# A change to a kernel

A Trainium2 kernel in Tile. Each change is traced through the code before it is run; then its result is given, and at the end why.

## The inputs

From the reference program:

~~~python
D_MODEL = 2048
BATCH = 1
SEQ = 256
DEPTH = 2
MEM_TOKENS = 256
EPS = 1e-6
ROPE_THETA = 10000.0
Q_BLOCK = 128
MLA_HEADS = D_MODEL // 256
QK_NOPE_DIM = 128
QK_ROPE_DIM = 64
QK_HEAD_DIM = QK_NOPE_DIM + QK_ROPE_DIM
V_HEAD_DIM = 128
Q_LORA_RANK = D_MODEL // 4
KV_LORA_RANK = D_MODEL // 8
MLA_WIDTH = MLA_HEADS * V_HEAD_DIM
CONV_WIDTH = D_MODEL // 4
CONV_K = 3
MEM_HEADS = 4
MEM_HEAD_DIM = D_MODEL // 16
MEM_WIDTH = MEM_HEADS * MEM_HEAD_DIM
MIX_WIDTH = MLA_WIDTH + CONV_WIDTH + MEM_WIDTH
IN_SPLITS = (Q_LORA_RANK, KV_LORA_RANK, QK_ROPE_DIM, CONV_WIDTH, CONV_WIDTH, CONV_WIDTH, MEM_WIDTH, MIX_WIDTH)
IN_COLS = Q_LORA_RANK + KV_LORA_RANK + QK_ROPE_DIM + 3 * CONV_WIDTH + MEM_WIDTH + MIX_WIDTH
DEPTH_2 = 1
GRID_W = 64
CTX_LEN = 256
N_MIXERS = 3
N_MOD = 6
MLP_HIDDEN = 4 * D_MODEL
NORM_EPS = 1e-6
FNET_GROUPS = 8
FNET_GROUP_DIM = D_MODEL // FNET_GROUPS
HGRN_EXPAND = 128
HGRN_HEADS = D_MODEL // HGRN_EXPAND
HGRN_DK = HGRN_EXPAND
HGRN_CHUNK = 16
def setup_inputs(seed=0):
    out = dict(first_inputs(seed))
    for name, value in second_inputs(seed + 1).items():
        if name != "x":
            out[name + "_2"] = value
    return out
def setup_inputs(seed=0):
    import zlib
    import numpy as np
    out = dict(_drawn_inputs(seed))
    spreads = {}
    factors = {'q_norm_g': 8.0, 'kv_norm_g': 8.0, 'mem_norm_g': 8.0, 'b_mod_2': 6.4, 'norm_g_2': 4.31}
    for name, (base, spread) in spreads.items():
        noise = np.random.default_rng([zlib.crc32(name.encode()), seed]).standard_normal(out[name].shape)
        drawn = base * np.exp(spread * noise) if base else spread * noise
        out[name] = __import__('jax').numpy.asarray(drawn.astype(out[name].dtype))
    for name, factor in factors.items():
        out[name] = (out[name] * factor).astype(out[name].dtype)
    return out
~~~

## The kernel

This version passes the check below.

~~~python
import math
from contextlib import ExitStack
import numpy as np
import concourse.bass as bass
import concourse.tile as tile
from concourse import mybir
from concourse.masks import make_identity
F32 = mybir.dt.float32
F32R = mybir.dt.float32r
I32 = mybir.dt.int32
AF = mybir.ActivationFunctionType
ALU = mybir.AluOpType
AX = mybir.AxisListType
P = 128
D = 2048
S = 256
KD = D // P
EPS = 1e-6
NH = 8
QD = 192
SLOTS = 23
COL_Q, COL_KV, COL_GB, COL_GC, COL_X, COL_QM, COL_G = 0, 512, 832, 1344, 1856, 2368, 2880
def inv_freq():
    f = np.float32
    return (f(1.0) / (f(10000.0) ** (np.arange(0, 64, 2, dtype=f) / f(64)))).astype(f).reshape(1, 32)
def half_turns():
    m = np.zeros((P, P), np.float32)
    for i in range(P):
        m[i + 32 if i % 64 < 32 else i - 32, i] = -1.0 if i % 64 < 32 else 1.0
    return m
def fourier_tables():
    i = np.arange(256)
    ang = 2.0 * np.pi * ((i[:, None] * i[None, :]) % 256) / 256.0
    c, s = np.cos(ang), np.sin(ang)
    a = np.concatenate([c[:, :128], s[:, :128]], axis=1)
    a[:, 128] = c[:, 128]
    return np.stack([a, c, s]).astype(np.float32)
def two_pi_parts():
    rest, parts = 2.0 * math.pi, []
    for _ in range(3):
        e = math.floor(math.log2(rest))
        q = 2.0 ** (e - 7)
        parts.append(math.floor(rest / q) * q)
        rest -= parts[-1]
    parts.append(rest)
    return parts
class Block:
    def __init__(self, tc, a, ctx):
        self.tc, self.nc, self.a = tc, tc.nc, a
        pool = lambda name, bufs, **k: ctx.enter_context(tc.tile_pool(name=name, bufs=bufs, **k))
        self.const = pool("const", 1)
        self.main = pool("main", SLOTS)
        self.wp = pool("wp", 1)
        self.tmp = pool("tmp", 1)
        self.ps = pool("ps", 4, space=bass.MemoryType.PSUM)
        self.n = 0
    def nm(self, s):
        self.n += 1
        return f"{s}_{self.n}"
    def slot(self, shape, dt=F32):
        return self.main.tile(shape, dt, tag="s4", name=self.nm("s4"))
    def t(self, tag, bufs, shape, dt=F32):
        return self.tmp.tile(shape, dt, tag=tag, name=self.nm(tag), bufs=bufs)
    def half(self, shape, dt=F32):
        return self.t("g2", 8, shape, dt)
    def t1(self, shape):
        return self.t("t1", 2, shape)
    def small(self, shape, dt=F32):
        return self.t("sm", 16, shape, dt)
    def acc(self):
        return self.ps.tile([P, 512], F32, tag="acc", name=self.nm("acc"), bufs=4)
    def hs(self):
        return self.ps.tile([P, 512], F32, tag="hs", name=self.nm("hs"), bufs=2)
    def tp(self):
        return self.ps.tile([P, 512], F32, tag="tp", name=self.nm("tp"), bufs=2)
    def spread(self):
        self.flip = not getattr(self, "flip", False)
        return self.tp() if self.flip else self.acc()
    def wsplit(self, src, heads=False):
        nc = self.nc
        shp = list(src.shape)
        n = int(np.prod(shp[1:]))
        raw = self.wp.tile([P, 1024], F32, tag="wr", name=self.nm("wr"), bufs=3)
        hi = self.wp.tile([P, 1024], F32R, tag="wh", name=self.nm("wh"), bufs=4)
        lo = self.wp.tile([P, 1024], F32R, tag="wl", name=self.nm("wl"), bufs=4)
        def view(t):
            t = t[:, :n]
            return t.rearrange("p (a b) -> p a b", a=shp[1])
        nc.sync.dma_start(view(raw), src)
        if heads:
            cut = lambda t, a, b: view(t)[:, :, a:b].rearrange("p k (h c) -> p k h c", h=2)
            full = view(raw).rearrange("p k (h c) -> p k h c", h=2)
            for a, b, part in ((0, 2 * P, full[:, :, :, 0:P]), (2 * P, 2 * QD, full[:, :, :, P:QD])):
                nc.scalar.copy(cut(hi, a, b), part)
                nc.vector.tensor_sub(cut(lo, a, b), part, cut(hi, a, b).bitcast(F32))
        else:
            nc.scalar.copy(hi[:, :n], raw[:, :n])
            nc.vector.tensor_sub(lo[:, :n], raw[:, :n], hi[:, :n].bitcast(F32))
        self.wmod_tick()
        return view(hi), view(lo)
    def mm_tok(self, o, tb, act, wh, wl, first, last):
        nc = self.nc
        xh, xl = (act[:, h, tb * P:(tb + 1) * P] for h in range(2))
        nc.tensor.matmul(o, xh, wh, start=first, stop=False)
        nc.tensor.matmul(o, xh, wl, start=False, stop=False)
        nc.tensor.matmul(o, xl, wh, start=False, stop=last)
    def gemm_tok(self, pairs, wsrc, n, evac):
        ps = [self.acc() for _ in range(2)]
        for i, at in enumerate(pairs):
            hi, lo = self.wsplit(wsrc(i))
            for k in range(2):
                for tb in range(2):
                    self.mm_tok(ps[tb][:, :n], tb, at[:, k], hi[:, k, :], lo[:, k, :], i + k == 0,
                                i == len(pairs) - 1 and k == 1)
        for tb in range(2):
            evac(tb, ps[tb][:, :n])
    def gemm_tok_quads(self, pairs, ks, w3, c0, evac, after=None):
        tiles, n = [], 2 * len(pairs)
        ps = [self.acc()[:, :256] for _ in range(2)]
        def step(tb, i):
            if i // 4 == len(tiles):
                base = min(ks[i // 2])
                tiles.append((base, self.wsplit(w3[:, base:base + 4, c0:c0 + 256])))
            base, (hi, lo) = tiles[i // 4]
            k = ks[i // 2][i % 2] - base
            self.mm_tok(ps[tb], tb, pairs[i // 2][:, i % 2], hi[:, k], lo[:, k], i == 0, i == n - 1)
        if after is None:
            for i in range(n):
                for tb in range(2):
                    step(tb, i)
            for tb in range(2):
                evac(tb, ps[tb])
        else:
            for tb in range(2):
                step(tb, 0)
            for tb in range(2):
                for i in range(1, n):
                    step(tb, i)
                evac(tb, ps[tb])
                after(tb)
    def mm_feat(self, ps, wh, wl, act, first, last):
        nc = self.nc
        def a():
            nc.tensor.matmul(ps, wh, act.rearrange("p h t -> p (h t)"), start=first, stop=last)
        def b():
            nc.tensor.matmul(ps[:, S:], wl, act[:, 0, :], start=False, stop=False)
        if last and not first:
            b()
            a()
        else:
            a()
            b()
    def fold(self, ps, dst=None):
        nc = self.nc
        t = self.t("tf", 3, [P, S])
        nc.scalar.copy(t, ps[:, S:])
        dst = t if dst is None else dst
        nc.vector.tensor_tensor(dst, ps[:, :S], t, op=ALU.add)
        return dst
    def gemm_feat(self, at, w3, c0, evac):
        ps = [self.acc() for _ in range(2)]
        nk = 2 * len(at)
        for i in range(nk // 4):
            hi, lo = self.wsplit(w3[:, 4 * i:4 * i + 4, c0:c0 + 256])
            for kk in range(4):
                k = 4 * i + kk
                for b in range(2):
                    self.mm_feat(ps[b], hi[:, kk, b * P:(b + 1) * P], lo[:, kk, b * P:(b + 1) * P],
                                 at[k // 2][:, k % 2], k == 0, k == nk - 1)
        for b in range(2):
            evac(b, ps[b])
    def rstd(self, ss, n):
        nc = self.nc
        w = ss.shape[-1]
        v = self.small([P, w])
        r = self.small([P, w])
        nc.vector.tensor_scalar(v, ss, 1.0 / n, EPS, op0=ALU.mult, op1=ALU.add)
        nc.gpsimd.tensor_tensor(r, v, self.mhalf[:, :w], op=ALU.pow)
        return r
    def square_sum(self, out, src):
        j = self.t("jk", 1, [P, 512], mybir.dt.bfloat16)
        self.nc.scalar.activation(j[:, :src.shape[-1]], src, AF.Square, accum_out=out)
    def sum_rstd(self, ss, n):
        s = self.small([P, 2])
        self.nc.vector.tensor_reduce(out=s, in_=ss, axis=AX.X, op=ALU.add)
        return self.rstd(s, n)
    def block_rstd(self, ss, n):
        s = self.small([P, 1])
        self.nc.vector.tensor_reduce(out=s, in_=ss, axis=AX.X, op=ALU.add)
        return self.rstd(s, n)
    def across(self, r):
        nc = self.nc
        ps = self.tp()
        for tb in range(2):
            dg = self.t1([P, P])
            nc.vector.tensor_scalar(dg, self.ident, r[:, tb:tb + 1], None, op0=ALU.mult)
            nc.tensor.matmul(ps[:, tb * P:(tb + 1) * P], self.ones, dg, start=True, stop=True)
        rb = self.t("rb", 1, [P, S])
        nc.scalar.copy(rb, ps[:, :S])
        return rb
    def split_into(self, dst, src):
        self.nc.scalar.copy(dst[0], src)
        self.nc.vector.tensor_sub(dst[1], src, dst[0].bitcast(F32))
    def transpose_scaled(self, cols, nk, g):
        nc = self.nc
        out = []
        for kp in range(nk // 2):
            ps = self.spread()
            for j in range(2):
                for tb in range(2):
                    o = j * S + tb * P
                    nc.tensor.transpose(ps[:, o:o + P], cols(tb, 2 * kp + j), self.ident)
            at = self.slot([P, 2, 2, S], F32R)
            for j in range(2):
                k = 2 * kp + j
                src = ps[:, j * S:(j + 1) * S]
                nc.scalar.activation(at[:, j, 0, :], src, AF.Copy, scale=g[:, k:k + 1])
                nc.vector.scalar_tensor_tensor(at[:, j, 1, :], in0=src, scalar=g[:, k:k + 1],
                                               in1=at[:, j, 0, :].bitcast(F32), op0=ALU.mult, op1=ALU.subtract)
            out.append(at)
        return out
    def transposed_block(self, x, tb, r, put):
        nc = self.nc
        for c in range(4):
            xs = self.half([P, 512])
            nc.scalar.activation(xs, x[:, tb, c * 512:(c + 1) * 512], AF.Copy, scale=r)
            ps = self.spread()
            for j in range(4):
                nc.tensor.transpose(ps[:, j * P:(j + 1) * P], xs[:, j * P:(j + 1) * P], self.ident)
            put(c, ps)
    def setup(self):
        nc, a, c = self.nc, self.a, self.const
        self.ident = c.tile([P, P], F32, name="ident")
        make_identity(nc, self.ident)
        self.ones = c.tile([P, P], F32, name="ones")
        nc.vector.memset(self.ones, 1.0)
        self.mhalf = c.tile([P, 2], F32, name="mhalf")
        nc.vector.memset(self.mhalf, -0.5)
        self.ones_r = c.tile([P, P], F32R, name="ones_r")
        nc.vector.tensor_copy(self.ones_r, self.ones)
        self.rot = c.tile([P, P], F32, name="rot")
        nc.scalar.dma_start(self.rot, a["rot"])
        self.col = {}
        def bring(items, name):
            n = sum(s.shape[0] for _, s in items)
            r = self.t1([P, P])
            at = 0
            for key, s in items:
                nc.scalar.dma_start(r[at:at + s.shape[0], :], s)
                at += s.shape[0]
            ps = self.tp()
            nc.tensor.transpose(ps[:, :n], r[:n, :], self.ident[:n, :n])
            t = c.tile([P, n], F32, name=name)
            nc.vector.tensor_copy(t, ps[:, :n])
            at = 0
            for key, s in items:
                self.col[key] = t[:, at:at + s.shape[0]]
                at += s.shape[0]
        self.bring = bring
    def rope(self):
        nc, a, c = self.nc, self.a, self.const
        pi = self.small([P, 2], I32)
        nc.scalar.dma_start(pi, a["positions"].rearrange("o (b p) -> p (o b)", p=P))
        fr = self.t1([P, 32])
        nc.scalar.dma_start(fr, a["inv_freq"].to_broadcast([P, 32]))
        pf = self.small([P, 2])
        nc.vector.tensor_copy(pf, pi)
        ang = self.t1([P, 2, 32])
        for tb in range(2):
            nc.vector.tensor_scalar(ang[:, tb], fr, pf[:, tb:tb + 1], None, op0=ALU.mult)
        magic = 1.5 * 2.0 ** 23
        parts = two_pi_parts()
        w = self.half([P, 4, 2, 32])
        big, near, turn, r = (w[:, i] for i in range(4))
        def nearest(dst, src, unit):
            nc.vector.tensor_scalar(dst, src, 1.0 / unit, magic, op0=ALU.mult, op1=ALU.add)
            nc.vector.tensor_scalar(dst, dst, magic, None, op0=ALU.subtract)
        def less(dst, k, unit, src):
            nc.vector.scalar_tensor_tensor(dst, in0=k, scalar=-unit, in1=src, op0=ALU.mult, op1=ALU.add)
        nearest(big, ang, 2.0 * math.pi * 8192)
        less(near, big, 8192 * parts[0], ang)
        for p in parts[1:]:
            less(near, big, 8192 * p, near)
        nearest(turn, near, 2.0 * math.pi)
        less(r, big, 8192 * parts[0], ang)
        less(r, turn, parts[0], r)
        for p in parts[1:]:
            less(r, big, 8192 * p, r)
            less(r, turn, p, r)
        lim = 3.1415925
        nc.vector.tensor_scalar(r, r, lim, -lim, op0=ALU.min, op1=ALU.max)
        nc.vector.scalar_tensor_tensor(near, in0=r, scalar=-1.0, in1=r, op0=ALU.mult, op1=ALU.max)
        nc.vector.tensor_scalar(near, near, -1.0, math.pi / 2, op0=ALU.mult, op1=ALU.add)
        rep = self.half([P, 2, 2, 4, 32])
        for f, src in ((0, near), (1, r)):
            nc.scalar.activation(rep[:, f, :, 0], src, AF.Sin)
            for i in range(1, 4):
                nc.vector.tensor_copy(rep[:, f, :, i], rep[:, f, :, 0])
        ps = self.tp()
        for f in range(2):
            for tb in range(2):
                nc.tensor.transpose(ps[:, (2 * f + tb) * P:(2 * f + tb + 1) * P],
                                    rep[:, f, tb].rearrange("p a b -> p (a b)"), self.ident)
        self.table = c.tile([P, 2, S], F32, name="table")
        nc.scalar.copy(self.table.rearrange("p a b -> p (a b)"), ps)
    def rotate(self, dst, z):
        nc = self.nc
        ps = self.tp()
        nc.tensor.matmul(ps[:, :S], self.rot, z, start=True, stop=True)
        t = self.t1([P, S])
        nc.vector.tensor_tensor(t, ps[:, :S], self.table[:, 1], op=ALU.mult)
        nc.vector.tensor_tensor(dst, z, self.table[:, 0], op=ALU.mult)
        nc.vector.tensor_tensor(dst, dst, t, op=ALU.add)
    def wmod_init(self):
        nc, a = self.nc, self.a
        t = self.small([P, KD])
        self.cs = self.const.tile([P, KD], F32, name="cs")
        nc.scalar.activation(t, self.col["c"], AF.Tanh, scale=0.5)
        nc.vector.tensor_scalar(self.cs, self.col["c"], 0.5, None, op0=ALU.mult)
        nc.vector.scalar_tensor_tensor(self.cs, in0=t, scalar=1.0, in1=self.cs, op0=ALU.add, op1=ALU.mult)
        self.wm3 = a["w_mod_2"][0].rearrange("(k p) n -> p k n", p=P)
        self.mod = {}
        self.rate = 0.0
        self.credit = 0.0
        self.wm_done = 0
        self.wm_gen = self.wmod_steps()
        for i in (0, 1, 3, 4):
            self.mod[i] = self.const.tile([P, KD], F32, name=f"mod{i}")
    def wmod_steps(self):
        nc, a = self.nc, self.a
        for i in (1, 0, 4, 3, 2, 5):
            if i in (2, 5):
                self.mod[i] = self.row_gain(a["norm_g_2"][0, 1:2] if i == 2 else a["norm_g_2"][0, 3:4])
            for h in range(2):
                c0 = i * D + h * 1024
                acc = self.wp.tile([P, 1024], F32, tag="wma", name=self.nm("wma"), bufs=1)
                for k in range(KD):
                    w = self.wp.tile([P, 1024], F32, tag="wmr", name=self.nm("wmr"), bufs=2)
                    nc.sync.dma_start(w, self.wm3[:, k, c0:c0 + 1024])
                    if k == 0:
                        nc.vector.tensor_scalar(acc, w, self.cs[:, 0:1], None, op0=ALU.mult)
                    else:
                        nc.vector.scalar_tensor_tensor(acc, in0=w, scalar=self.cs[:, k:k + 1], in1=acc,
                                                       op0=ALU.mult, op1=ALU.add)
                    if k < KD - 1:
                        yield
                if i in (2, 5):
                    b = self.wp.tile([P, 1024], F32, tag="wmr", name=self.nm("wmr"), bufs=2)
                    nc.sync.dma_start(b[0:1, :], a["b_mod_2"][:, c0:c0 + 1024])
                    nc.vector.tensor_tensor(acc[0:1, :], acc[0:1, :], b[0:1, :], op=ALU.add)
                    hi = self.wp.tile([P, 1024], F32R, tag="wh", name=self.nm("wh"), bufs=4)
                    lo = self.wp.tile([P, 1024], F32R, tag="wl", name=self.nm("wl"), bufs=4)
                    self.split_into((hi, lo), acc)
                    for j in range(2):
                        ps = self.tp()
                        nc.tensor.matmul(ps, self.ones_r, hi[:, j * 512:(j + 1) * 512], start=True, stop=False)
                        nc.tensor.matmul(ps, self.ones_r, lo[:, j * 512:(j + 1) * 512], start=False, stop=True)
                        g = self.mod[i][2 * h + j]
                        nc.vector.tensor_tensor(g, ps, g, op=ALU.mult)
                else:
                    ps = self.tp()
                    for j in range(8):
                        nc.tensor.matmul(ps[:, j:j + 1], acc[:, j * P:(j + 1) * P], self.ones[:, 0:1],
                                         start=True, stop=True)
                    bc = self.col["b0" if i < 2 else "b1"]
                    b0 = (i % 3) * KD + 8 * h
                    nc.vector.tensor_tensor(self.mod[i][:, 8 * h:8 * h + 8], ps[:, :8], bc[:, b0:b0 + 8], op=ALU.add)
                yield
    def wmod_tick(self):
        self.credit = min(self.credit + self.rate, 2.0)
        while self.credit >= 1.0 and self.wm_done < self.limit:
            self.credit -= 1.0
            self.wmod_until(self.wm_done + 1)
    def wmod_until(self, n):
        while self.wm_done < n:
            next(self.wm_gen, None)
            self.wm_done += 1
    def row_gain(self, row):
        ts = [self.slot([P, 1024]) for _ in range(2)]
        parts = [ts[c // 2][:, (c % 2) * 512:(c % 2 + 1) * 512] for c in range(4)]
        for c in range(4):
            self.nc.sync.dma_start(parts[c], row[:, c * 512:(c + 1) * 512].to_broadcast([P, 512]))
        return parts
    def project(self, x, pairs, w3, ks, gain, og=None, then=None, tail=None, before_last=None, hold=False):
        nc = self.nc
        fresh = og is None
        if fresh:
            og = [self.slot([P, 2, 512]) for _ in range(4)]
        ss, sx = self.small([P, 2, 5]), self.small([P, 2, 4])
        ready, done = [], [0]
        def evac(c, off, tb, ps):
            n = ps.shape[-1]
            o = og[c][:, tb, off:off + n]
            if not fresh:
                nc.vector.tensor_tensor(o, ps, o, op=ALU.add)
                ps = o
            i = c + (off > 0)
            self.square_sum(ss[:, tb, i:i + 1], ps)
            nc.vector.tensor_tensor(o, ps, gain[c][:, off:off + n], op=ALU.mult)
        def after(tb):
            r = self.block_rstd(ss[:, tb], D)
            for c in range(4):
                xc = x[:, tb, c * 512:(c + 1) * 512]
                nc.vector.scalar_tensor_tensor(xc, in0=og[c][:, tb, :], scalar=r, in1=xc, op0=ALU.mult, op1=ALU.add)
                if tail is None:
                    self.square_sum(sx[:, tb, c:c + 1], xc)
                else:
                    tail(tb, c, xc)
            if then is not None:
                ready.append(self.block_rstd(sx[:, tb], D))
                if tb == 1 or not hold:
                    while done[0] < len(ready):
                        then(done[0], ready[done[0]])
                        done[0] += 1
        for c in range(3):
            self.gemm_tok(pairs, lambda i: w3[:, ks[i][0]:ks[i][1] + 1:ks[i][1] - ks[i][0], c * 512:(c + 1) * 512],
                          512, lambda tb, ps: evac(c, 0, tb, ps))
        self.gemm_tok_quads(pairs, ks, w3, 1536, lambda tb, ps: evac(3, 0, tb, ps))
        if before_last is not None:
            before_last()
        self.gemm_tok_quads(pairs, ks, w3, 1792, lambda tb, ps: evac(3, 256, tb, ps), after)
    def head(self, qk, scale, v, evac):
        nc = self.nc
        sc = self.hs()
        for qb in range(2):
            o = sc[:, qb * S:(qb + 1) * S]
            for i, (q, k) in enumerate(qk):
                nc.tensor.matmul(o, q[:, qb * P:(qb + 1) * P], k, start=(i == 0), stop=(i == len(qk) - 1))
        m = self.small([P, 2])
        nc.vector.tensor_reduce(out=m, in_=sc.rearrange("p (a b) -> p a b", a=2), axis=AX.X, op=ALU.max)
        nc.vector.tensor_scalar(m, m, -scale, None, op0=ALU.mult)
        p = self.t("hp", 2, [P, 2, S])
        rs = self.small([P, 2])
        for qb in range(2):
            nc.scalar.activation(p[:, qb], sc[:, qb * S:(qb + 1) * S], AF.Exp, bias=m[:, qb:qb + 1], scale=scale,
                                 accum_out=rs[:, qb:qb + 1])
        nc.vector.reciprocal(rs, rs)
        for qb in range(2):
            nc.vector.tensor_scalar(p[:, qb], p[:, qb], rs[:, qb:qb + 1], None, op0=ALU.mult)
        ps = self.hs()
        for kc in range(2):
            for qb in range(2):
                o = kc * S + qb * P
                nc.tensor.transpose(ps[:, o:o + P], p[:, qb, kc * P:(kc + 1) * P], self.ident)
        pt = self.t("ht", 1, [P, 2, S])
        nc.scalar.copy(pt.rearrange("p a b -> p (a b)"), ps)
        out = self.hs()
        for kc in range(2):
            nc.tensor.matmul(out[:, :S], v(kc), pt[:, kc], start=(kc == 0), stop=(kc == 1))
        evac(out[:, :S])
    def gated(self, y, j, out, gate):
        nc = self.nc
        t = self.t("tg", 2, [P, S])
        nc.vector.scalar_tensor_tensor(t, in0=out, scalar=0.5, in1=gate, op0=ALU.mult, op1=ALU.mult)
        self.split_into((y[:, j, 0, :], y[:, j, 1, :]), t)
    def gate_group(self, at, w3, c0, dst):
        nc = self.nc
        def evac(b, ps):
            z = self.fold(ps, dst[:, b])
            th = self.t("tt", 1, [P, S])
            nc.scalar.activation(th, z, AF.Tanh, scale=0.5)
            nc.vector.scalar_tensor_tensor(z, in0=th, scalar=1.0, in1=z, op0=ALU.add, op1=ALU.mult)
        self.gemm_feat(at, w3, c0, evac)
    def memory_transposed(self, l):
        nc, a = self.nc, self.a
        mem = a["mem"][0].rearrange("(b p) n -> p b n", p=P)
        ss = self.small([P, 2, 4])
        at = []
        for c in range(4):
            mt = self.wp.tile([P, 1024], F32, tag="wr", name=self.nm("wr"), bufs=3)
            mt = mt.rearrange("p (b n) -> p b n", b=2)
            nc.sync.dma_start(mt, mem[:, :, c * 512:(c + 1) * 512])
            k0 = l * KD + 4 * c
            at += self.transpose_scaled(lambda tb, k: mt[:, tb, k * P:(k + 1) * P], 4, self.col["mem"][:, k0:k0 + 4])
            for tb in range(2):
                self.square_sum(ss[:, tb, c:c + 1], mt[:, tb, :])
        r = self.sum_rstd(ss, D)
        return at, r, self.across(r)
    def memory(self, l, at, r, rb):
        nc, a = self.nc, self.a
        mk = self.slot([P, 4, S])
        wk = a["w_mk"][l].rearrange("(k p) n -> p k n", p=P)
        wv = a["w_mv"][l].rearrange("(k p) n -> p k n", p=P)
        for g in range(2):
            def evac(b, ps):
                z = self.fold(ps, mk[:, 2 * g + b])
                nc.vector.tensor_tensor(z, z, rb, op=ALU.mult)
            self.gemm_feat(at, wk, g * 256, evac)
        mv = self.slot([P, 2, 512])
        self.gemm_tok(at, lambda i: wv[:, 2 * i:2 * i + 2, :], 512,
                      lambda tb, ps: nc.scalar.activation(mv[:, tb], ps, AF.Copy, scale=r[:, tb:tb + 1]))
        return mk, mv
    def layer_input(self, l, x):
        nc = self.nc
        at = []
        g = self.col["pre"][:, l * KD:(l + 1) * KD]
        def take(tb, r):
            if not at:
                at.extend(self.slot([P, 2, 2, S], F32R) for _ in range(8))
            e = slice(tb * P, (tb + 1) * P)
            def put(q, ps):
                for j in range(4):
                    k = 4 * q + j
                    hi, lo = (at[k // 2][:, k % 2, h, e] for h in range(2))
                    src = ps[:, j * P:(j + 1) * P]
                    nc.scalar.activation(hi, src, AF.Copy, scale=g[:, k:k + 1])
                    nc.vector.scalar_tensor_tensor(lo, in0=src, scalar=g[:, k:k + 1], in1=hi.bitcast(F32),
                                                   op0=ALU.mult, op1=ALU.subtract)
            self.transposed_block(x, tb, r, put)
        return at, take
    def layer(self, l, at, mk, mv):
        nc, a = self.nc, self.a
        wi = a["w_in"][l].rearrange("(k p) n -> p k n", p=P)
        def latent(c0, n, rank, key, nk):
            z = self.slot([P, 2, n])
            sq = self.small([P, 2])
            def evac(tb, ps):
                nc.scalar.copy(z[:, tb], ps)
                self.square_sum(sq[:, tb:tb + 1], z[:, tb, 0:rank])
            self.gemm_tok(at, lambda i: wi[:, 2 * i:2 * i + 2, c0:c0 + n], n, evac)
            rz = self.rstd(sq, rank)
            for tb in range(2):
                nc.scalar.activation(z[:, tb, 0:rank], z[:, tb, 0:rank], AF.Copy, scale=rz[:, tb:tb + 1])
            return z, lambda: self.transpose_scaled(lambda tb, k: z[:, tb, k * P:(k + 1) * P], nk,
                                                    self.col[key][:, nk * l:nk * l + nk])
        zq, make_ql = latent(COL_Q, 512, 512, "q", 4)
        zk, make_kl = latent(COL_KV, 320, 256, "kv", 2)
        qm = self.slot([P, 4, S])
        for g in range(2):
            self.gemm_feat(at, wi, COL_QM + g * 256, lambda b, ps: self.fold(ps, qm[:, 2 * g + b]))
        ql = make_ql()
        kl = make_kl()
        kd = self.t1([P, 2, 2, 64])
        for i in range(2):
            nc.gpsimd.tensor_copy(kd[:, :, i, :], zk[:, :, 256:320])
        ps = self.tp()
        for tb in range(2):
            nc.tensor.transpose(ps[:, tb * P:(tb + 1) * P], kd[:, tb].rearrange("p a b -> p (a b)"), self.ident)
        kz = self.t1([P, S])
        nc.scalar.copy(kz, ps[:, :S])
        kpe = self.t("kpe", 1, [P, S])
        self.rotate(kpe, kz)
        y = {}
        def mem_pair(g):
            gt = self.half([P, 2, S])
            self.gate_group(at, wi, COL_G + 1536 + g * 256, gt)
            y[6 + g] = self.slot([P, 2, 2, S], F32R)
            for j in range(2):
                h = 2 * g + j
                self.head([(qm[:, h], mk[:, h])], P ** -0.5, lambda kc: mv[:, kc, h * P:(h + 1) * P],
                          lambda out: self.gated(y[6 + g], j, out, gt[:, j]))
        wq = a["w_uq"][l].rearrange("(k p) n -> p k n", p=P)
        wkv = a["w_ukv"][l].rearrange("(k p) n -> p k n", p=P)
        def lift(g):
            qn, kn, vt = (self.half([P, 2, S]) for _ in range(3))
            qpe = self.t("qpe", 2, [P, S])
            ps = [self.acc() for _ in range(3)]
            for i in range(2):
                hi, lo = self.wsplit(wq[:, 2 * i:2 * i + 2, 2 * g * QD:(2 * g + 2) * QD], heads=True)
                for kk in range(2):
                    act, first, last = ql[i][:, kk], i + kk == 0, i + kk == 2
                    for j in range(3):
                        e = slice(j * P, (j + 1) * P)
                        self.mm_feat(ps[j], hi[:, kk, e], lo[:, kk, e], act, first, last)
            for j in range(2):
                self.fold(ps[j], qn[:, j])
            self.rotate(qpe, self.fold(ps[2]))
            ps = [self.acc() for _ in range(2)]
            pv = self.tp()
            hi, lo = (t.rearrange("p k (h c) -> p k h c", c=P)
                      for t in self.wsplit(wkv[:, :, g * 512:(g + 1) * 512]))
            for kk in range(2):
                for j in range(2):
                    self.mm_feat(ps[j], hi[:, kk, 2 * j], lo[:, kk, 2 * j], kl[0][:, kk], kk == 0, kk == 1)
            for tb in range(2):
                o = pv[:, tb * S:(tb + 1) * S].rearrange("p (a b) -> p a b", a=2)
                for kk in range(2):
                    xh, xl = (kl[0][:, kk, h, tb * P:(tb + 1) * P] for h in range(2))
                    wh, wl = hi[:, kk, 1::2], lo[:, kk, 1::2]
                    nc.tensor.matmul(o, xh, wh, start=(kk == 0), stop=False)
                    nc.tensor.matmul(o, xh, wl, start=False, stop=False)
                    nc.tensor.matmul(o, xl, wh, start=False, stop=(kk == 1))
            for j in range(2):
                self.fold(ps[j], kn[:, j])
            nc.scalar.copy(vt.rearrange("p a b -> p (a b)"), pv)
            return qn, qpe, kn, vt
        def main_pair(g, parts):
            qn, qpe, kn, vt = parts
            gt = self.half([P, 2, S])
            self.gate_group(at, wi, COL_G + g * 256, gt)
            y[g] = self.slot([P, 2, 2, S], F32R)
            for j in range(2):
                e = slice(64 * j, 64 * j + 64)
                self.head([(qn[:, j], kn[:, j]), (qpe[e], kpe[e])], QD ** -0.5,
                          lambda kc: vt[:, kc, j * P:(j + 1) * P],
                          lambda out: self.gated(y[g], j, out, gt[:, j]))
        cw = self.col["conv"][:, 12 * l:12 * l + 12]
        def conv_half(g):
            gz = self.half([P, 2, S])
            u = self.t("u", 1, [P, 2, S + 2])
            nc.gpsimd.memset(u[:, :, 0:1], 0.0)
            nc.gpsimd.memset(u[:, :, S + 1:S + 2], 0.0)
            self.gemm_feat(at, wi, COL_GC + g * 256, lambda b, ps: self.fold(ps, gz[:, b]))
            def evac_u(b, ps):
                t = self.fold(ps)
                nc.vector.tensor_tensor(u[:, b, 1:S + 1], t, gz[:, b], op=ALU.mult)
            self.gemm_feat(at, wi, COL_X + g * 256, evac_u)
            cv = self.half([P, 2, S])
            for b in range(2):
                w = lambda j: cw[:, 4 * j + 2 * g + b:4 * j + 2 * g + b + 1]
                nc.vector.tensor_scalar(cv[:, b], u[:, b, 0:S], w(0), None, op0=ALU.mult)
                for j in (1, 2):
                    nc.vector.scalar_tensor_tensor(cv[:, b], in0=u[:, b, j:j + S], scalar=w(j), in1=cv[:, b],
                                                   op0=ALU.mult, op1=ALU.add)
            def evac_b(b, ps):
                t = self.fold(ps)
                nc.vector.tensor_tensor(cv[:, b], cv[:, b], t, op=ALU.mult)
            self.gemm_feat(at, wi, COL_GB + g * 256, evac_b)
            gt = self.half([P, 2, S])
            self.gate_group(at, wi, COL_G + 1024 + g * 256, gt)
            y[4 + g] = self.slot([P, 2, 2, S], F32R)
            for b in range(2):
                self.gated(y[4 + g], b, cv[:, b], gt[:, b])
        mem_pair(0)
        lifted = lift(0)
        mem_pair(1)
        for g in range(4):
            main_pair(g, lifted)
            if g < 3:
                lifted = lift(g + 1)
        gain = self.row_gain(a["post_norm_g"][l:l + 1])
        conv_half(0)
        conv_half(1)
        order = (6, 7, 0, 1, 2, 3, 4, 5)
        return ([y[i] for i in order], a["w_o"][l].rearrange("(k p) n -> p k n", p=P),
                [(2 * i, 2 * i + 1) for i in order], gain)
    def fnet_prepare(self):
        nc = self.nc
        self.tables = []
        for i in range(3):
            raw = self.half([P, 2, 256])
            nc.sync.dma_start(raw, self.a["fourier"][i].rearrange("(b p) n -> p b n", p=P))
            if i == 0:
                self.tables.append(raw)
            else:
                t = self.slot([P, 2, 2, 256], F32R)
                self.split_into((t[:, :, 0, :], t[:, :, 1, :]), raw)
                self.tables.append(t)
        gs, sh = self.small([P, KD]), self.small([P, KD])
        nc.vector.tensor_scalar(gs, self.mod[1], 1.0, None, op0=ALU.add)
        nc.vector.tensor_tensor(gs, gs, self.col["n0"], op=ALU.mult)
        nc.vector.tensor_scalar(sh, self.mod[0], float(S), None, op0=ALU.mult)
        self.fscale = gs, sh
    def fnet_take(self, tb, r):
        t = self.tables[0][:, tb]
        self.nc.vector.tensor_scalar(t, t, r, None, op0=ALU.mult)
    def fnet(self, x):
        nc, a = self.nc, self.a
        ta, cg, sg = self.tables
        gs, sh = self.fscale
        pt = {}
        for gp in range(4):
            for nh in range(2):
                w = self.half([P, 2, 256])
                c = 4 * gp + nh
                for j in range(2):
                    k = c + 2 * j
                    ps = self.spread()[:, :256]
                    for tb in range(2):
                        nc.tensor.matmul(ps, x[:, tb, k * P:(k + 1) * P], ta[:, tb, :], start=(tb == 0), stop=(tb == 1))
                    nc.scalar.activation(w[:, j], ps, AF.Copy, scale=gs[:, k:k + 1])
                nc.vector.tensor_tensor(w[:, :, 0], w[:, :, 0], sh[:, c:c + 3:2], op=ALU.add)
                t = self.slot([P, 2, 2, 256], F32R)
                self.split_into((t[:, :, 0, :], t[:, :, 1, :]), w)
                pt[gp, nh] = t
        zt, ks = [], []
        for gp in range(4):
            for mh in range(2):
                ps, p1 = self.acc(), self.tp()
                m = slice(mh * P, (mh + 1) * P)
                def mm(o, tab, cols):
                    n = 0
                    for nh in range(2):
                        for ti, pi in ((0, 0), (0, 1), (1, 0)):
                            nc.tensor.matmul(o, tab[:, nh, ti, m], pt[gp, nh][:, :, pi, cols], start=(n == 0), stop=(n == 5))
                            n += 1
                mm(ps[:, 0:256].rearrange("p (a b) -> p a b", a=2), cg, slice(0, 128))
                mm(ps[:, 256:512].rearrange("p (a b) -> p a b", a=2), sg, slice(128, 256))
                mm(p1[:, 0:2].rearrange("p (a b) -> p a b", a=2), cg, slice(128, 129))
                u = ps[:, 0:256].rearrange("p (a b) -> p a b", a=2)
                v = self.t1([P, 2, 128])
                nc.scalar.copy(v.rearrange("p a b -> p (a b)"), ps[:, 256:512])
                nc.gpsimd.memset(v[:, :, 0:1], 0.0)
                z = self.half([P, 2, 256])
                nc.vector.tensor_tensor(z[:, :, 0:128], u, v, op=ALU.subtract)
                nc.vector.tensor_tensor(z[:, :, 255:128:-1], u[:, :, 1:128], v[:, :, 1:128], op=ALU.add)
                nc.vector.tensor_copy(z[:, :, 128], p1[:, 0:2])
                t = self.slot([P, 2, 2, S], F32R)
                self.split_into((t[:, :, 0, :], t[:, :, 1, :]), z)
                zt.append(t)
                ks.append((4 * gp + mh, 4 * gp + mh + 2))
        return zt, a["fnet_w_out_2"][0].rearrange("(k p) n -> p k n", p=P), ks, self.mod[2]
    def mlp_input(self, x):
        nc = self.nc
        at = []
        gs = self.small([P, KD])
        sh = self.mod[3]
        nc.vector.tensor_scalar(gs, self.mod[4], 1.0, None, op0=ALU.add)
        nc.vector.tensor_tensor(gs, gs, self.col["n2"], op=ALU.mult)
        def take(tb, r):
            if not at:
                at.extend(self.slot([P, 2, 2, S], F32R) for _ in range(8))
            e = slice(tb * P, (tb + 1) * P)
            def put(q, ps):
                h = self.half([P, 4, P])
                for j in range(4):
                    k = 4 * q + j
                    nc.vector.tensor_scalar(h[:, j], ps[:, j * P:(j + 1) * P], gs[:, k:k + 1], sh[:, k:k + 1],
                                            op0=ALU.mult, op1=ALU.add)
                for i in range(2):
                    t = at[2 * q + i]
                    self.split_into((t[:, :, 0, e], t[:, :, 1, e]), h[:, 2 * i:2 * i + 2])
            self.transposed_block(x, tb, r, put)
        return at, take
    def mlp(self, x, at, out):
        nc, a = self.nc, self.a
        w1 = a["w_mlp_in_2"][0].rearrange("(k p) n -> p k n", p=P)
        w2 = a["w_mlp_out_2"][0].rearrange("(k p) n -> p k n", p=P)
        hid, parts = {}, 8
        def rise(q):
            hid[q] = []
            for g in range(4):
                t = self.slot([P, 2, 2, S], F32R)
                hid[q].append(t)
                def evac(b, ps):
                    s = self.fold(ps)
                    nc.vector.scalar_tensor_tensor(s, in0=s, scalar=0.0, in1=s, op0=ALU.max, op1=ALU.mult)
                    self.split_into((t[:, b, 0, :], t[:, b, 1, :]), s)
                self.gemm_feat(at, w1, q * 1024 + g * 256, evac)
        og = []
        def fall(q):
            for c in range(4):
                if q == 0:
                    og.append(self.slot([P, 2, 512]))
                o = og[c]
                def evac(tb, ps):
                    if q == 0:
                        nc.scalar.copy(o[:, tb], ps)
                    else:
                        nc.vector.tensor_tensor(o[:, tb], ps, o[:, tb], op=ALU.add)
                self.gemm_tok(hid[q], lambda i: w2[:, 8 * q + 2 * i:8 * q + 2 * i + 2, c * 512:(c + 1) * 512], 512, evac)
        rise(0)
        for q in range(1, parts):
            rise(q)
            fall(q - 1)
        self.wmod_until(192)
        k0 = 8 * (parts - 1)
        self.project(x, hid[parts - 1], w2, [(k0 + 2 * i, k0 + 2 * i + 1) for i in range(4)], self.mod[5], og=og,
                     tail=lambda tb, c, xc: nc.sync.dma_start(out[tb * P:(tb + 1) * P, c * 512:(c + 1) * 512], xc))
    def run(self):
        nc, a = self.nc, self.a
        self.setup()
        ng = a["norm_g_2"]
        vec = lambda t: t.rearrange("l (k p) -> (l k) p", p=P)
        self.bring([("mem", vec(a["mem_norm_g"]))], "cols_m")
        self.rate, self.limit, self.credit = 0.0, 128, 0.0
        mem = self.memory_transposed(0)
        self.bring([("pre", vec(a["pre_norm_g"])), ("n0", vec(ng[0, 0:1])), ("n2", vec(ng[0, 2:3])),
                    ("c", vec(a["c_2"])), ("q", vec(a["q_norm_g"])), ("kv", vec(a["kv_norm_g"]))], "cols_a")
        b = a["b_mod_2"]
        self.bring([("conv", a["conv_w"].rearrange("l j (k p) -> (l j k) p", p=P)),
                    ("b0", vec(b[:, 0:2 * D])), ("b1", vec(b[:, 3 * D:5 * D]))], "cols_b")
        kv = self.memory(0, *mem)
        x = self.const.tile([P, 2, D], F32, name="x")
        sx = self.small([P, 2, 4])
        for c in range(4):
            nc.sync.dma_start(x[:, :, c * 512:(c + 1) * 512],
                              a["x"][0].rearrange("(b p) n -> p b n", p=P)[:, :, c * 512:(c + 1) * 512])
            for tb in range(2):
                self.square_sum(sx[:, tb, c:c + 1], x[:, tb, c * 512:(c + 1) * 512])
        at, take = self.layer_input(0, x)
        for tb in range(2):
            take(tb, self.block_rstd(sx[:, tb], D))
        self.rope()
        self.wmod_init()
        self.rate = 0.56
        args = self.layer(0, at, *kv)
        got = []
        at, take = self.layer_input(1, x)
        self.project(x, *args, then=take, hold=True, before_last=lambda: got.append(self.memory_transposed(1)))
        kv = self.memory(1, *got[0])
        args = self.layer(1, at, *kv)
        self.wmod_until(128)
        self.rate, self.limit = 1.0, 160
        self.fnet_prepare()
        self.project(x, *args, then=self.fnet_take)
        self.wmod_until(160)
        args = self.fnet(x)
        at, take = self.mlp_input(x)
        self.project(x, *args, then=take)
        self.rate, self.limit = 0.2, 192
        self.mlp(x, at, a["out"])
_INS = ["x", "mem", "positions", "pre_norm_g", "w_in", "q_norm_g", "w_uq", "kv_norm_g", "w_ukv", "conv_w",
        "mem_norm_g", "w_mk", "w_mv", "w_o", "post_norm_g", "c_2", "w_mod_2", "b_mod_2", "norm_g_2",
        "w_mlp_in_2", "w_mlp_out_2", "fnet_w_out_2"]
_CONSTS = [("inv_freq", inv_freq), ("fourier", fourier_tables), ("rot", half_turns)]
def kernel(**inputs):
    import concourse.bacc as bacc
    from concourse.bass_utils import run_bass_kernel_spmd
    nc = bacc.Bacc("TRN2", target_bir_lowering=False, num_devices=1)
    arrays, args = {}, {}
    given = [(n, np.ascontiguousarray(inputs[n])) for n in _INS]
    given += [(n, f()) for n, f in _CONSTS]
    for name, arr in given:
        arrays[f"in_{name}_dram"] = arr
        args[name] = nc.dram_tensor(f"in_{name}_dram", arr.shape, mybir.dt.from_np(arr.dtype),
                                    kind="ExternalInput").ap()
    out = nc.dram_tensor("out_0_dram", (1, S, D), F32, kind="ExternalOutput").ap()
    args["out"] = out[0]
    with tile.TileContext(nc) as tc, ExitStack() as ctx:
        Block(tc, args, ctx).run()
    r = run_bass_kernel_spmd(nc, [arrays], core_ids=[0])
    return r.results[0]["out_0_dram"]
~~~

## The check

Each version is built for the chip and then run in the instruction-level simulator with its race detector on. The run must end, and the outputs must be finite and agree with the reference within bounds. A version can fail by a data race, a semaphore race, a deadlock, NaN or inf, wrong values, a read of memory that it has not written, or a refusal by the build. The simulator fills memory that was never written with NaN and refuses most reads of bytes that still belong to an earlier tile. Tile gives a tile its slot at its first write; tiles of one tag take their slots in the order in which the code first writes them, while other ready work may be reordered; a deadlock over slots is found when the kernel is built.

## Change 1, to the kernel above

~~~diff
--- before.py
+++ after.py
@@ -169,14 +169,15 @@
                                  at[k // 2][:, k % 2], k == 0, k == nk - 1)
         for b in range(2):
             evac(b, ps[b])
+    def power(self, v):
+        w = v.shape[-1]
+        r = self.small([P, w])
+        self.nc.gpsimd.tensor_tensor(r, v, self.mhalf[:, :w], op=ALU.pow)
+        return r
     def rstd(self, ss, n):
-        nc = self.nc
-        w = ss.shape[-1]
-        v = self.small([P, w])
-        r = self.small([P, w])
-        nc.vector.tensor_scalar(v, ss, 1.0 / n, EPS, op0=ALU.mult, op1=ALU.add)
-        nc.gpsimd.tensor_tensor(r, v, self.mhalf[:, :w], op=ALU.pow)
-        return r
+        v = self.small([P, ss.shape[-1]])
+        self.nc.vector.tensor_scalar(v, ss, 1.0 / n, EPS, op0=ALU.mult, op1=ALU.add)
+        return self.power(v)
     def square_sum(self, out, src):
         j = self.t("jk", 1, [P, 512], mybir.dt.bfloat16)
         self.nc.scalar.activation(j[:, :src.shape[-1]], src, AF.Square, accum_out=out)
@@ -185,9 +186,9 @@
         self.nc.vector.tensor_reduce(out=s, in_=ss, axis=AX.X, op=ALU.add)
         return self.rstd(s, n)
     def block_rstd(self, ss, n):
-        s = self.small([P, 1])
-        self.nc.vector.tensor_reduce(out=s, in_=ss, axis=AX.X, op=ALU.add)
-        return self.rstd(s, n)
+        v, j = self.small([P, 1]), self.small([P, ss.shape[-1]])
+        self.nc.vector.tensor_scalar(j, ss, 1.0 / n, EPS, op0=ALU.mult, op1=ALU.add, accum_out=v)
+        return self.power(v)
     def across(self, r):
         nc = self.nc
         ps = self.tp()
@@ -381,13 +382,13 @@
         for c in range(4):
             self.nc.sync.dma_start(parts[c], row[:, c * 512:(c + 1) * 512].to_broadcast([P, 512]))
         return parts
-    def project(self, x, pairs, w3, ks, gain, og=None, then=None, tail=None, before_last=None, hold=False):
+    def project(self, x, pairs, w3, ks, gain, og=None, then=None, tail=None, before_last=None, late=True):
         nc = self.nc
         fresh = og is None
         if fresh:
             og = [self.slot([P, 2, 512]) for _ in range(4)]
-        ss, sx = self.small([P, 2, 5]), self.small([P, 2, 4])
-        ready, done = [], [0]
+        ss = self.small([P, 2, 5 if late else 4])
+        sx = self.small([P, 2, 4]) if tail is None else None
         def evac(c, off, tb, ps):
             n = ps.shape[-1]
             o = og[c][:, tb, off:off + n]
@@ -407,18 +408,23 @@
                 else:
                     tail(tb, c, xc)
             if then is not None:
-                ready.append(self.block_rstd(sx[:, tb], D))
-                if tb == 1 or not hold:
-                    while done[0] < len(ready):
-                        then(done[0], ready[done[0]])
-                        done[0] += 1
-        for c in range(3):
+                then(tb, self.block_rstd(sx[:, tb], D))
+        def group(c):
             self.gemm_tok(pairs, lambda i: w3[:, ks[i][0]:ks[i][1] + 1:ks[i][1] - ks[i][0], c * 512:(c + 1) * 512],
                           512, lambda tb, ps: evac(c, 0, tb, ps))
-        self.gemm_tok_quads(pairs, ks, w3, 1536, lambda tb, ps: evac(3, 0, tb, ps))
+        for c in range(3):
+            group(c)
         if before_last is not None:
             before_last()
-        self.gemm_tok_quads(pairs, ks, w3, 1792, lambda tb, ps: evac(3, 256, tb, ps), after)
+        rate, self.rate = self.rate, 0.0
+        if late:
+            self.gemm_tok_quads(pairs, ks, w3, 1536, lambda tb, ps: evac(3, 0, tb, ps))
+            self.gemm_tok_quads(pairs, ks, w3, 1792, lambda tb, ps: evac(3, 256, tb, ps), after)
+        else:
+            group(3)
+            for tb in range(2):
+                after(tb)
+        self.rate = rate
     def head(self, qk, scale, v, evac):
         nc = self.nc
         sc = self.hs()
@@ -476,7 +482,7 @@
                 self.square_sum(ss[:, tb, c:c + 1], mt[:, tb, :])
         r = self.sum_rstd(ss, D)
         return at, r, self.across(r)
-    def memory(self, l, at, r, rb):
+    def memory(self, l, at, r, rb, between=None):
         nc, a = self.nc, self.a
         mk = self.slot([P, 4, S])
         wk = a["w_mk"][l].rearrange("(k p) n -> p k n", p=P)
@@ -486,6 +492,8 @@
                 z = self.fold(ps, mk[:, 2 * g + b])
                 nc.vector.tensor_tensor(z, z, rb, op=ALU.mult)
             self.gemm_feat(at, wk, g * 256, evac)
+        if between is not None:
+            between()
         mv = self.slot([P, 2, 512])
         self.gemm_tok(at, lambda i: wv[:, 2 * i:2 * i + 2, :], 512,
                       lambda tb, ps: nc.scalar.activation(mv[:, tb], ps, AF.Copy, scale=r[:, tb:tb + 1]))
@@ -676,7 +684,7 @@
         zt, ks = [], []
         for gp in range(4):
             for mh in range(2):
-                ps, p1 = self.acc(), self.tp()
+                pu, pv = self.acc(), self.tp()
                 m = slice(mh * P, (mh + 1) * P)
                 def mm(o, tab, cols):
                     n = 0
@@ -684,17 +692,16 @@
                         for ti, pi in ((0, 0), (0, 1), (1, 0)):
                             nc.tensor.matmul(o, tab[:, nh, ti, m], pt[gp, nh][:, :, pi, cols], start=(n == 0), stop=(n == 5))
                             n += 1
-                mm(ps[:, 0:256].rearrange("p (a b) -> p a b", a=2), cg, slice(0, 128))
-                mm(ps[:, 256:512].rearrange("p (a b) -> p a b", a=2), sg, slice(128, 256))
-                mm(p1[:, 0:2].rearrange("p (a b) -> p a b", a=2), cg, slice(128, 129))
-                u = ps[:, 0:256].rearrange("p (a b) -> p a b", a=2)
+                u = pu[:, 0:260].rearrange("p (a b) -> p a b", a=2)
+                mm(u, cg, slice(0, 130))
+                mm(pv[:, 0:256].rearrange("p (a b) -> p a b", a=2), sg, slice(128, 256))
                 v = self.t1([P, 2, 128])
-                nc.scalar.copy(v.rearrange("p a b -> p (a b)"), ps[:, 256:512])
+                nc.scalar.copy(v.rearrange("p a b -> p (a b)"), pv[:, 0:256])
                 nc.gpsimd.memset(v[:, :, 0:1], 0.0)
                 z = self.half([P, 2, 256])
-                nc.vector.tensor_tensor(z[:, :, 0:128], u, v, op=ALU.subtract)
+                nc.vector.tensor_tensor(z[:, :, 0:128], u[:, :, 0:128], v, op=ALU.subtract)
                 nc.vector.tensor_tensor(z[:, :, 255:128:-1], u[:, :, 1:128], v[:, :, 1:128], op=ALU.add)
-                nc.vector.tensor_copy(z[:, :, 128], p1[:, 0:2])
+                nc.vector.tensor_copy(z[:, :, 128], u[:, :, 128])
                 t = self.slot([P, 2, 2, S], F32R)
                 self.split_into((t[:, :, 0, :], t[:, :, 1, :]), z)
                 zt.append(t)
@@ -770,31 +777,31 @@
         b = a["b_mod_2"]
         self.bring([("conv", a["conv_w"].rearrange("l j (k p) -> (l j k) p", p=P)),
                     ("b0", vec(b[:, 0:2 * D])), ("b1", vec(b[:, 3 * D:5 * D]))], "cols_b")
-        kv = self.memory(0, *mem)
         x = self.const.tile([P, 2, D], F32, name="x")
         sx = self.small([P, 2, 4])
-        for c in range(4):
-            nc.sync.dma_start(x[:, :, c * 512:(c + 1) * 512],
-                              a["x"][0].rearrange("(b p) n -> p b n", p=P)[:, :, c * 512:(c + 1) * 512])
+        at, take = self.layer_input(0, x)
+        def first():
+            for c in range(4):
+                nc.sync.dma_start(x[:, :, c * 512:(c + 1) * 512],
+                                  a["x"][0].rearrange("(b p) n -> p b n", p=P)[:, :, c * 512:(c + 1) * 512])
+                for tb in range(2):
+                    self.square_sum(sx[:, tb, c:c + 1], x[:, tb, c * 512:(c + 1) * 512])
             for tb in range(2):
-                self.square_sum(sx[:, tb, c:c + 1], x[:, tb, c * 512:(c + 1) * 512])
-        at, take = self.layer_input(0, x)
-        for tb in range(2):
-            take(tb, self.block_rstd(sx[:, tb], D))
+                take(tb, self.block_rstd(sx[:, tb], D))
+        kv = self.memory(0, *mem, between=first)
         self.rope()
         self.wmod_init()
-        self.rate = 0.56
+        self.rate, self.limit = 0.66, 160
         args = self.layer(0, at, *kv)
-        got = []
+        got, rs = [], []
         at, take = self.layer_input(1, x)
-        self.project(x, *args, then=take, hold=True, before_last=lambda: got.append(self.memory_transposed(1)))
-        kv = self.memory(1, *got[0])
+        self.project(x, *args, then=lambda tb, r: rs.append(r), late=False,
+                     before_last=lambda: got.append(self.memory_transposed(1)))
+        kv = self.memory(1, *got[0], between=lambda: [take(tb, rs[tb]) for tb in range(2)])
         args = self.layer(1, at, *kv)
         self.wmod_until(128)
-        self.rate, self.limit = 1.0, 160
         self.fnet_prepare()
-        self.project(x, *args, then=self.fnet_take)
-        self.wmod_until(160)
+        self.project(x, *args, then=self.fnet_take, before_last=lambda: self.wmod_until(160))
         args = self.fnet(x)
         at, take = self.mlp_input(x)
         self.project(x, *args, then=take)
~~~

### Trace

1. The diff, hunk by hunk.
 a. `rstd` is split into `rstd` and `power`. Tag `sm` is used as before.
 b. `block_rstd`: the reduce and the scale/EPS step become one `tensor_scalar` with `accum_out=v`. A new dead output `j` is in `sm`.
 c. `project`: `hold` goes and `late` comes. `ss` has 5 or 4 columns and `sx` exists only without `tail`. `before_last` moves ahead of the whole fourth column group, and `self.rate` is 0 during that group.
 d. `memory`: `between` runs after the `mk` gemms.
 e. `fnet`: `pu` holds 2×130 columns in one `acc` bank, `pv` holds the sine product in a `tp` bank, and `p1` is gone.
 f. `run`: x load and layer 0 input move inside `memory(0)`. Rate 0.66 and limit 160 apply from layer 0. Layer 1 input moves inside `memory(1)`. `wmod_until(160)` moves into the third projection phase's `before_last`.

2. `block_rstd`. `accum_out=v` is [P,1] fp32 and `j` is [P,4] or [P,5]. The Trainium skill lists `tensor_scalar` with an accumulator output as a VectorE form, the accumulator read being a second instruction. The code fixes op1 as add. If add is the reduction with EPS as its seed, v = sum/n + EPS. If EPS is applied per element before an add reduction, v = sum/n + 4e-6 or 5e-6. Against mean squares of order one, the two differ by only a few parts in a million. Which one holds is not printed, but neither harms the value. `v` is read by `power` on GpSimd, which uses `self.mhalf[:, :1]`, written in `setup`. `j` is written and never read, so it only occupies a slot briefly.

3. Are all columns of `ss` written before the reduction? Late: c = 0, 1, 2 give i = 0, 1, 2. `evac(3, 0)` gives 3 and `evac(3, 256)` gives 4, five of five. Not late: `group(3)` gives i = 3, four of four. `sx` is None only with `tail`, where `after` takes the `tail` branch and `then` is None. In `run`, `sx` gets c = 0..3 for both tb in `first` before `take`. Nothing unwritten is read.

4. `fnet`. `u = pu[:, 0:260]` viewed as [P,2,130] is 1040 bytes, inside one 2 KiB bank. The moving operand `pt[gp, nh][:, :, pi, 0:130]` is [P,2,130], and all 256 columns are written by `split_into`. Columns 0–127 are the cosine part, 128 is `c[:, 128]`, 129 is sine column 1 and its output is not used. Six matmuls run, first with start, last with stop. `pv` has its own bank and its own start, so neither start clears the other's bits. `v` copies `pv[:, 0:256]`, and its column 0 is zeroed by the memset as before. z columns 0–127, 255..129 and 128 read u[0:128], u[1:128] and u[128]. VectorE takes just one PSUM input (u), with v in SBUF. The arithmetic is unchanged.

5. The modulation generator with limit 160. Steps 1–128 cover i = 1, 0, 4, 3 (32 each). Step 129 enters i = 2 and `row_gain` takes two `s4` slots. When does that happen? `layer` calls `wsplit` 16 + 8 (latents, qm), 8 (mem pairs), 12 (lifts), 16 (main pairs), 32 (conv) = 92 times. The first `project` has 24 ticks at 0.66, and its fourth group adds none. `memory(1)` has 16. Layer 1 thus begins after 132 ticks. Step 129 needs 129/0.66 = 195.5, so tick 196, which is layer 1's 64th. The 60th ends `main_pair(3)`, so this is the last tick of the first GC gemm in `conv_half(0)`.

6. Slots there: `at` 8, y[6], y[7], y[0]..y[3] = 6, `gain` 2, new gain 2 = 18; `y[4]`, `y[5]` raise it to 20 of 23. mk, mv, qm, ql, kl have no later reader. Then `fnet_prepare` adds two: 8 + 2 + 2 + 2 = 14, and `og` makes 18. In `fnet`: tables 2, mod 2, pt 8, zt 8 = 20. In the fnet projection: zt 8, mod 2, og 4, at 8 = 22. All fit.

7. Other slot peaks. First `project`: y 8, gain 2, og 4, then `memory_transposed(1)` adds 8 = 22. `memory(1)`: memory tiles 8, mk 1, at 8, mv 1 = 18, with the projection over. `memory(0)` peaks the same at 18. In `mlp`: at 8, two hid groups 8, og 4, gain 2 = 22.

8. Tags `wh` and `wl`, four buffers. In the late path with eight `pairs`, `gemm_tok_quads(..., after)` keeps four tile pairs alive until tb = 1. If step 144, 160, 176 or 192 ran in such a tick, it could need a fifth `wh` tile while four are held, and would have to wait until a held one is released. Could leftover credit fire it with rate 0? `while self.credit >= 1.0 and self.wm_done < self.limit`. Layer 1's projection: `before_last` brings wm_done to 160 = limit. The fnet projection: still 160. The last: `wmod_until(192)` precedes it and limit is 192. In the first projection, not late, credit is below 1 after each tick, and `gemm_tok` holds one pair at a time anyway. The loop condition blocks it in every case.

9. Step 144 falls on tick 219 (layer 1's 87th, a GB gemm): one `wh`, one `wl` and `tp` tiles, while at most the gemm's current pair is held. Step 160 falls within the three groups or in `before_last`, again with at most one pair held. The gemm holds two `acc` banks, not `tp`.

10. Moved reads. `layer_input(0)` reads `col["pre"]`, brought before it. `fnet_prepare` needs mod[0] and mod[1], complete at 128, and `wmod_until(128)` stands before it (already 147). `fnet` returns `mod[2]`, complete at 160 before its projection. The list `at` for layer 1 is filled inside `memory(1)`, before `layer(1, at, *kv)`. `rs` holds two [P,1] `sm` tiles, made in `after(0)` and `after(1)` after x is updated. Allocations until their use are about six, plus the memory's `r` and the `ss`/`sx` pair, well under 16.

11. PSUM and temporaries for moved `take`: `transposed_block` uses g2 halves and `spread()`. At `between` the `mk` gemms have been evacuated and the `mv` accumulators are not yet written. `rb` was last read by the `mk` evacuation. Tile orders these accesses by its own dependencies.

12. Weighing: no fault found. The riskiest access is the early two-slot `row_gain` with the later `wh` use, closed by 20 of 23 slots and by `self.wm_done < self.limit` in the late groups. The remaining doubt is the exact accumulator semantics of `tensor_scalar`, where the two readings considered give an acceptable value. The forecast is that the version passes.

Verdict before the run: it passes the check (chance of passing: 85 in 100).

### Result

The version passed the check.

## Why change 1 passed

A near version read memory that it had not written, or went out of bounds:

~~~text
RuntimeError: Attempt to read data for sbuf tensor sm_798_3756 (id: 683) accessed memory that's potentially conflicting with
  - sm_149_779 (line 63, 
~~~

From that version to this one:

~~~diff
--- before.py
+++ after.py
@@ -388,5 +388,6 @@
         if fresh:
             og = [self.slot([P, 2, 512]) for _ in range(4)]
-        ss, sx = self.small([P, 2, 5]), self.small([P, 2, 4])
+        ss = self.small([P, 2, 5 if late else 4])
+        sx = self.small([P, 2, 4]) if tail is None else None
         def evac(c, off, tb, ps):
             n = ps.shape[-1]
~~~

The easiest place to break is the new `late=False` path of `project`. With `group(3)`, `evac` always gets `off` 0, so `i = c + (off > 0)` takes only the values 0 to 3. Then `after` calls `self.block_rstd(ss[:, tb], D)`, which reads every column of `ss`. The line that keeps this right is `ss = self.small([P, 2, 5 if late else 4])`: four columns written, four read. The late path writes column 4 through `evac(3, 256, tb, ps)` and has five.

The near version differs there by `ss, sx = self.small([P, 2, 5]), self.small([P, 2, 4])`. In the first projection its column 4 is never written, yet the `tensor_scalar` reads it. The slot still holds bytes of an earlier `sm` tile there, so the message names a read of one `sm` tile that conflicts with another. The number 798 is the count of `nm` calls: counted through the code, the first projection's four `og` tiles take 794 to 797 and its `ss` takes 798, so `sm_798_3756` is this `ss`; 149 is the tile `t` of `wmod_init`. The `sx` half of the differing lines only skips a tile that the `tail` path never reads.

The rule comes from the check's description and the message: most reads of bytes that still belong to an earlier tile are refused, and this one was.

On a chip. No chip run of this version is shown, and a pass in the simulator leaves that open.

The trace in hindsight. The forecast was right. Step 3 decided it: four of four columns without `late`, five of five with it, which is what the near version breaks. Step 1f is false in "the third projection phase's `before_last`": `wmod_until(160)` goes into the layer 1 projection, the second of four. Step 12 weighs badly in "The riskiest access is the early two-slot `row_gain`": the near version's failure points to the `ss` width. The recounts of steps 5 to 9 hold: 92 ticks a layer, 132 before layer 1, ticks 196 and 219, peaks of 22 slots. Step 2 rested on a guess about how `accum_out` treats EPS and on mean squares "of order one"; the pass settles that the values agree within the check, not which reading holds.

To carry over. When a change gives a loop a path that writes fewer columns of a statistics tile, check that the tile's width shrinks with it wherever a later reduction reads the whole tile.
